# A change to a kernel

A Trainium2 kernel in Tile. Each change is traced through the code before it is run; then its result is given, and at the end why.

## The inputs

From the reference program:

~~~python
D_MODEL = 1024
BATCH = 1
SEQ = 512
DEPTH = 1
CHUNK = 64
N_HEADS = 8
HEAD_DIM = 64
ATTN_WIDTH = N_HEADS * HEAD_DIM
N_IDX_HEADS = 4
IDX_DIM = 64
TOPK_MAX = 256
Q_BLOCK = 128
POOL_WINDOWS = (2, 4, 8, 16)
N_POOL_GROUPS = 4
POOL_WIDTH = 512
POOL_GROUP = POOL_WIDTH // N_POOL_GROUPS
N_BRANCHES = 2
PEER_HEADS = 8
PEER_QDIM = 128
PEER_HALF = PEER_QDIM // 2
N_KEYS = 128
N_EXPERTS = N_KEYS * N_KEYS
PEER_TOPK = 16
TOKEN_BLOCK = 128
EPS = 1e-6
IN_SIZES = (ATTN_WIDTH, HEAD_DIM, HEAD_DIM, N_IDX_HEADS * IDX_DIM, IDX_DIM, N_IDX_HEADS, POOL_WIDTH, N_BRANCHES * D_MODEL)
IN_WIDTH = sum(IN_SIZES)
DEPTH_2 = 2
N_MIXERS = 2
PLE_DIM = 256
NEG_BIG = -1e30
A_HEADS = 16
A_KV_HEADS = 4
A_GROUP = A_HEADS // A_KV_HEADS
A_HEAD_DIM = D_MODEL // A_HEADS
A_WIDTH = A_HEADS * A_HEAD_DIM
A_KV_WIDTH = A_KV_HEADS * A_HEAD_DIM
A_IN = A_WIDTH + 2 * A_KV_WIDTH + A_WIDTH
WINDOW = 128
BLOCK = 128
B_HEADS = 16
B_NOPE = 64
B_ROPE = 32
B_VDIM = 64
B_WIDTH = B_HEADS * B_VDIM
def setup_inputs(seed=0):
    out = dict(first_inputs(seed))
    for name, value in second_inputs(seed + 1).items():
        if name != "x":
            out[name + "_2"] = value
    return out
def setup_inputs(seed=0):
    import zlib
    import numpy as np
    out = dict(_drawn_inputs(seed))
    spreads = {}
    factors = {'g_norm1': 4.342,
     'g_q': 8.0,
     'g_k': 8.0,
     'g_ik': 7.565,
     'g_norm2': 3.208,
     'norm_g_2': 4.573,
     'a_sink_2': 64.0,
     'b_q_norm_2': 8.0,
     'b_kv_norm_2': 8.0,
     'ple_norm_g_2': 14.509}
    for name, (base, spread) in spreads.items():
        noise = np.random.default_rng([zlib.crc32(name.encode()), seed]).standard_normal(out[name].shape)
        drawn = base * np.exp(spread * noise) if base else spread * noise
        out[name] = __import__('jax').numpy.asarray(drawn.astype(out[name].dtype))
    for name, factor in factors.items():
        out[name] = (out[name] * factor).astype(out[name].dtype)
    return out
~~~

## The kernel

This version passes the check below.

~~~python
from contextlib import ExitStack
import numpy as np
import concourse.bass as bass
import concourse.tile as tile
from concourse import mybir
from concourse._compat import with_exitstack
from concourse.masks import make_identity
FT = mybir.dt.float32
FR = mybir.dt.float32r
BF = mybir.dt.bfloat16
I32 = mybir.dt.int32
U32 = mybir.dt.uint32
AF = mybir.ActivationFunctionType
OP = mybir.AluOpType
AX = mybir.AxisListType
PSUM = bass.MemoryType.PSUM
P = 128
WB = 3
WS = 4
OT = 8
GB = 5
SPILL = 80
PACE = (60, 130, 66)
S = 512
NT = S // P
D = 1024
EPS = 1e-6
NEG = -1.0e30
MARK = -3.4028234663852886e38
LOW = -3.0e38
N_KEYS = 128
TOPK = 16
PH = 8
NSLOT = PH * TOPK
POOL_WINDOWS = (2, 4, 8, 16)
WIN = 128
A_HEADS = 16
B_HEADS = 16
B_SCALE = 96.0 ** -0.5
C_BAND = 0
C_DIST = C_BAND + 4 * 2 * P
C_WIN = C_DIST + 3 * P
C_COS = C_WIN + 3 * P
C_SIN = C_COS + NT * 16
C_J = C_SIN + NT * 16
C_N = C_J + 16
def shape_constants():
    c = np.zeros((P, C_N), np.float32)
    i = np.arange(P)
    band = np.zeros((4, 2, P, P), np.float32)
    first = np.zeros((4, P, P), np.float32)
    for g, w in enumerate(POOL_WINDOWS):
        d = i[None, :] - i[:, None]
        band[g, 0] = np.where((d >= 0) & (d < w), np.float32(1.0 / w), 0) - np.eye(P, dtype=np.float32)
        dp = d + P
        band[g, 1] = np.where((dp >= 0) & (dp < w), np.float32(1.0 / w), 0)
        cnt = np.minimum(i + 1, w).astype(np.float32)
        first[g] = np.where((d >= 0) & (d < w), (np.float32(1.0) / cnt)[None, :], 0) - np.eye(P, dtype=np.float32)
    c[:, C_BAND:C_DIST] = band.transpose(2, 0, 1, 3).reshape(P, -1)
    j = np.arange(3 * P)
    rel = (j[None, :] - P) - i[:, None]
    c[:, C_DIST:C_WIN] = np.abs(rel)
    c[:, C_WIN:C_COS] = np.where(np.abs(rel) <= WIN, 0.0, NEG)
    inv = (np.float32(10000.0) ** (-np.arange(16, dtype=np.float32) / np.float32(16))).astype(np.float32)
    ang = (np.arange(S, dtype=np.float32)[:, None] * inv[None, :]).astype(np.float32)
    cos, sin = np.cos(ang), np.sin(ang)
    c[:, C_COS:C_SIN] = cos.reshape(NT, P, 16).transpose(1, 0, 2).reshape(P, -1)
    c[:, C_SIN:C_J] = sin.reshape(NT, P, 16).transpose(1, 0, 2).reshape(P, -1)
    c[:, C_J:] = np.arange(16, dtype=np.float32)[None, :]
    rope = np.zeros((32, 2, S), np.float32)
    rope[:16, 0] = cos.T
    rope[16:, 0] = cos.T
    rope[:16, 1] = -sin.T
    rope[16:, 1] = sin.T
    rope = (rope * np.float32(B_SCALE)).astype(np.float32)
    return c, np.ascontiguousarray(first.transpose(1, 0, 2)), rope
@with_exitstack
def block_kernel(ctx: ExitStack, tc: tile.TileContext, A, out):
    nc = tc.nc
    dma = nc.sync.dma_start
    const = ctx.enter_context(tc.tile_pool(name="const", bufs=1))
    wpool = ctx.enter_context(tc.tile_pool(name="wpool", bufs=1))
    tmp = ctx.enter_context(tc.tile_pool(name="tmp", bufs=1))
    small = ctx.enter_context(tc.tile_pool(name="small", bufs=4))
    ps = ctx.enter_context(tc.tile_pool(name="ps", bufs=2, space=PSUM))
    dram = ctx.enter_context(tc.tile_pool(name="dram", bufs=1, space=bass.MemoryType.DRAM))
    def bcast(ap, n):
        return bass.AP(tensor=ap.tensor, offset=ap.offset, ap=[[0, P], [1, n]])
    c_sb = const.tile([P, 8], FT, name="c_sb")
    dma(c_sb, A["c"].rearrange("o (k p) -> p (o k)", p=P))
    x = const.tile([P, NT, D], FT, name="x")
    for t in range(NT):
        dma(x[:, t], A["x"].rearrange("b (t p) d -> p (b t) d", p=P)[:, t])
    ident = const.tile([P, P], FT, name="ident")
    make_identity(nc, ident)
    mhalf = const.tile([P, 16], FT, name="mhalf")
    nc.gpsimd.memset(mhalf, -0.5)
    def rinv(ss, n, width):
        m = small.tile([P, 16], FT, name="rv_m", tag="rv_m")
        r = small.tile([P, 16], FT, name="rv_r", tag="rv_r")
        nc.gpsimd.tensor_scalar(m[:, :n], ss, 1.0 / width, EPS, op0=OP.mult, op1=OP.add)
        nc.gpsimd.tensor_tensor(r[:, :n], m[:, :n], mhalf[:, :n], op=OP.pow)
        return r[:, :n]
    def row_r(src, width, junk):
        ss = small.tile([P, 1], FT, name="ss", tag="ss")
        nc.scalar.activation(junk[:, :width], src, AF.Square, accum_out=ss)
        return rinv(ss, 1, width)
    def to_fm(src, nk, act, t, k_at=0):
        hi, lo = act
        for k0 in range(0, nk, 4):
            n = min(4, nk - k0)
            p = ps.tile([P, 4, P], FT, name="tp", tag="tp")
            for k in range(n):
                nc.tensor.transpose(p[:, k], src[:, (k0 + k) * P:(k0 + k + 1) * P], ident)
            d = (slice(None), slice(k_at + k0, k_at + k0 + n), slice(t * P, (t + 1) * P))
            nc.scalar.activation(hi[d], p[:, :n], AF.Copy)
            nc.vector.tensor_sub(lo[d], p[:, :n], hi[d].bitcast(FT))
    def panel(W, k0, nk, n0, n, eng):
        raw = wpool.tile([P, 2, 512], FT, name="wraw", tag="wraw", bufs=WB)
        dma(raw[:, :nk, :n], W[k0 * P:(k0 + nk) * P, n0:n0 + n].rearrange("(k p) n -> p k n", p=P))
        hi = wpool.tile([P, 2, 512], FR, name="whi", tag="whi", bufs=WS)
        lo = wpool.tile([P, 2, 512], FR, name="wlo", tag="wlo", bufs=WS)
        nc.scalar.activation(hi[:, :nk, :n], raw[:, :nk, :n], AF.Copy)
        eng.tensor_sub(lo[:, :nk, :n], raw[:, :nk, :n], hi[:, :nk, :n].bitcast(FT))
        return [(hi[:, b, :n], lo[:, b, :n]) for b in range(nk)]
    def mm3(o, lh, ll, rh, rl, first, last):
        nc.tensor.matmul(o, lh, rh, start=first, stop=False)
        nc.tensor.matmul(o, lh, rl, start=False, stop=False)
        nc.tensor.matmul(o, ll, rh, start=False, stop=last)
    def linear(W, nk, n0, n, parts, product, evac, eng, by_part):
        accs, ws = {}, {}
        steps = [(k0, m) for k0 in range(0, nk, 2) for m in range(parts)]
        if by_part:
            steps.sort(key=lambda s: (s[1], s[0]))
        for k0, m in steps:
            if m not in accs:
                accs[m] = ps.tile([P, 512], FT, name="acc", tag="acc", bufs=4)
            if k0 not in ws:
                ws[k0] = panel(W, k0, min(2, nk - k0), n0, n, eng)
            for k, w in enumerate(ws[k0], k0):
                product(accs[m], m, k, w, k == 0, k == nk - 1)
            if by_part and k0 + 2 >= nk:
                evac(m, accs[m])
        if not by_part:
            for m in range(parts):
                evac(m, accs[m])
    def linear_tm(W, nk, n0, n, act, nt, evac, k_at=0, eng=nc.vector, by_part=False):
        def product(acc, t, k, w, first, last):
            s = (slice(None), k_at + k, slice(t * P, (t + 1) * P))
            mm3(acc[:, :n], act[0][s], act[1][s], w[0], w[1], first, last)
        linear(W, nk, n0, n, nt, product, lambda t, acc: evac(t, acc[:, :n]), eng, by_part)
    def linear_fm(W, nk, n0, n, act, nt, evac, k_at=0, eng=nc.vector, by_part=False):
        def product(acc, m, k, w, first, last):
            c = slice(m * P, (m + 1) * P)
            s = (slice(None), k_at + k, slice(0, nt * P))
            mm3(acc[:, :nt * P], w[0][:, c], w[1][:, c], act[0][s], act[1][s], first, last)
        linear(W, nk, n0, n, n // P, product, lambda m, acc: evac(m, acc[:, :nt * P]), eng, by_part)
    def fm_pair(pool, nk, nt):
        return (pool.tile([P, nk, nt * P], FR, name="fmh", tag="fmh"),
                pool.tile([P, nk, nt * P], FR, name="fml", tag="fml"))
    def gain(name, i, n):
        g = tmp.tile([P, D], FT, name="gain", tag="gain", bufs=2)
        dma(g[:, :n], bcast(A[name][i], n))
        return g[:, :n]
    gqk = const.tile([P, 3, 64], FT, name="gqk")
    dma(gqk[:, 0], bcast(A["g_q"][0], 64))
    dma(gqk[:, 1], bcast(A["g_k"][0], 64))
    dma(gqk[:, 2], bcast(A["g_ik"][0], 64))
    gk2 = const.tile([P, 64], FT, name="gk2")
    nc.vector.scalar_tensor_tensor(gk2, gqk[:, 0], 64.0 ** -0.5, gqk[:, 1], op0=OP.mult, op1=OP.mult)
    spool = const.tile([P, 4], FT, name="spool")
    dma(spool, A["s_pool"][0].rearrange("g d -> d g"))
    sink = const.tile([P, 16], FT, name="sink")
    dma(sink, bcast(A["a_sink_2"][0], 16))
    b1 = ExitStack()
    zp_ = b1.enter_context(tc.tile_pool(name="b1", bufs=1))
    att = b1.enter_context(tc.tile_pool(name="b1w", bufs=2))
    ada_d = dram.tile([48, P], FT, name="ada_d")
    c_b = tmp.tile([P, D], FT, name="c_b", tag="gain", bufs=2)
    dma(c_b, bcast(A["c"], D))
    vecs = zp_.tile([64, P], FT, name="vecs")
    dma(vecs[0:48], A["b_ada"][0].rearrange("(r p) -> r p", p=P))
    dma(vecs[48:56], A["g_norm1"][0].rearrange("(r p) -> r p", p=P))
    dma(vecs[56:64], A["g_norm2"][0].rearrange("(r p) -> r p", p=P))
    vcol = zp_.tile([P, 64], FT, name="vcol")
    p = ps.tile([P, 512], FT, name="tp", tag="tp")
    nc.tensor.transpose(p[:, 0:64], vecs, ident[:64, :64])
    nc.vector.tensor_copy(vcol, p[:, 0:64])
    nc.vector.tensor_scalar(vcol[:, 8:16], vcol[:, 8:16], 1.0, None, op0=OP.add)
    nc.vector.tensor_scalar(vcol[:, 32:40], vcol[:, 32:40], 1.0, None, op0=OP.add)
    def ada_piece(raw, part, k, col):
        at = part * 8 + k
        dma(raw, A["w_adaT"][at * P:(at + 1) * P])
        nc.vector.tensor_tensor_reduce(out=raw, in0=raw, in1=c_b, scale=1.0, scalar=vcol[:, at:at + 1],
                                       op0=OP.mult, op1=OP.add, accum_out=col)
    def do_ada(part, gain=False):
        col = small.tile([P, 8], FT, name="adac", tag="adac")
        for k in range(8):
            raw = wpool.tile([P, D], FT, name="wada", tag="wraw", bufs=WB)
            ada_piece(raw, part, k, col[:, k:k + 1])
        if gain:
            nc.vector.tensor_mul(col, col, vcol[:, 56:64])
        p = ps.tile([P, 512], FT, name="tp", tag="tp")
        nc.tensor.transpose(p[:8, 0:P], col, ident)
        row = small.tile([8, P], FT, name="adar", tag="adar", bufs=2)
        nc.vector.tensor_copy(row, p[:8, 0:P])
        dma(ada_d[part * 8:part * 8 + 8], row)
    def ada_row(part):
        g = tmp.tile([P, D], FT, name="gain", tag="gain", bufs=2)
        dma(g, ada_d[part * 8:part * 8 + 8].rearrange("(o k) p -> o (k p)", o=1).to_broadcast([P, D]))
        return g
    w_in = A["w_in"][0]
    act = fm_pair(zp_, 8, NT)
    zT = zp_.tile([P, 8, S], FT, name="zT", tag="gates")
    for t in range(NT):
        h = tmp.tile([P, D], FT, name="h", tag="h")
        r = row_r(x[:, t], D, h)
        nc.scalar.activation(h, x[:, t], AF.Copy, scale=r)
        for k0 in range(0, 8, 4):
            p = ps.tile([P, 4, P], FT, name="tp", tag="tp")
            for k in range(4):
                nc.tensor.transpose(p[:, k], h[:, (k0 + k) * P:(k0 + k + 1) * P], ident)
            nc.scalar.activation(zT[:, k0:k0 + 4, t * P:(t + 1) * P], p, AF.Copy)
    mod = zp_.tile([P, 8, 2], FT, name="mod")
    for k in range(8):
        for i in range(2):
            raw = zp_.tile([P, D], FT, name="wada", tag="w4", bufs=3)
            ada_piece(raw, 1 - i, k, mod[:, k, i:i + 1])
        nc.vector.tensor_mul(mod[:, k, 0:1], mod[:, k, 0:1], vcol[:, 48 + k:49 + k])
        nc.vector.tensor_scalar(zT[:, k], zT[:, k], mod[:, k, 0:1], mod[:, k, 1:2], op0=OP.mult, op1=OP.add)
        nc.scalar.activation(act[0][:, k], zT[:, k], AF.Copy)
        nc.vector.tensor_sub(act[1][:, k], zT[:, k], act[0][:, k].bitcast(FT))
    q_tm = zp_.tile([P, NT, 512], FT, name="q_tm")
    kv_tm = zp_.tile([P, NT, 452], FT, name="kv_tm")
    pool_tm = zp_.tile([P, NT, 512], FT, name="pool_tm")
    linear_tm(w_in, 8, 512, 452, act, NT, lambda t, p: nc.scalar.activation(kv_tm[:, t], p, AF.Copy))
    linear_tm(w_in, 8, 0, 512, act, NT, lambda t, p: nc.scalar.activation(q_tm[:, t], p, AF.Copy))
    qT = zp_.tile([P, 4, S], FT, name="qT")
    iqT = zp_.tile([P, 2, S], FT, name="iqT", tag="w4", bufs=3)
    kk = zp_.tile([P, 2, S], FT, name="kk", tag="w4", bufs=3)
    kT, ikT = kk[:, 0], kk[:, 1]
    iw = zp_.tile([P, NT, 4], FT, name="iw")
    for t in range(NT):
        sl = slice(t * P, (t + 1) * P)
        sq = att.tile([P, 512], FT, name="sq", tag="rel", bufs=1)
        nc.scalar.activation(sq, q_tm[:, t], AF.Square)
        ssq = small.tile([P, 16], FT, name="ssq", tag="ssq")
        nc.vector.reduce_sum(ssq[:, :8], sq.rearrange("p (h d) -> p h d", d=64), axis=AX.X)
        junk = tmp.tile([P, D], FT, name="h", tag="h")
        nc.scalar.activation(junk[:, :64], kv_tm[:, t, 0:64], AF.Square, accum_out=ssq[:, 8:9])
        nc.scalar.activation(junk[:, 64:128], kv_tm[:, t, 384:448], AF.Square, accum_out=ssq[:, 9:10])
        r = rinv(ssq[:, :10], 10, 64)
        qn = att.tile([P, 8, 64], FT, name="qn", tag="sc", bufs=3)
        nc.vector.tensor_mul(qn, q_tm[:, t].rearrange("p (h d) -> p h d", d=64),
                             r[:, 0:8, None].to_broadcast([P, 8, 64]))
        kn = att.tile([P, 2, 2, 64], FT, name="kn", tag="bias", bufs=1)
        for d in range(2):
            nc.vector.scalar_tensor_tensor(kn[:, 0, d], kv_tm[:, t, 0:64], r[:, 8:9], gk2, op0=OP.mult, op1=OP.mult)
            nc.vector.scalar_tensor_tensor(kn[:, 1, d], kv_tm[:, t, 384:448], r[:, 9:10], gqk[:, 2],
                                           op0=OP.mult, op1=OP.mult)
        p = ps.tile([P, 4, P], FT, name="tp", tag="tp")
        for k in range(2):
            nc.tensor.transpose(p[:, k], kn[:, k].rearrange("p a d -> p (a d)"), ident)
            nc.tensor.transpose(p[:, 2 + k], kv_tm[:, t, 128 + k * P:128 + (k + 1) * P], ident)
        nc.scalar.activation(kT[:, sl], p[:, 0], AF.Copy)
        nc.scalar.activation(ikT[:, sl], p[:, 1], AF.Copy)
        nc.scalar.activation(iqT[:, :, sl], p[:, 2:4], AF.Copy)
        p = ps.tile([P, 4, P], FT, name="tp", tag="tp")
        for k in range(4):
            nc.tensor.transpose(p[:, k], qn[:, 2 * k:2 * k + 2].rearrange("p a d -> p (a d)"), ident)
        nc.scalar.activation(qT[:, :, sl], p, AF.Copy)
        nc.vector.tensor_scalar(iw[:, t], kv_tm[:, t, 448:452], 1.0 / 16.0, None, op0=OP.mult)
    attn = q_tm
    for t in (1, 2, 3, 0):
        n = (t + 1) * P
        sl = slice(t * P, (t + 1) * P)
        bias = att.tile([P, S], FT, name="bias", tag="bias", bufs=1)
        if t == 0:
            nc.vector.memset(bias[:, :n], 0.0)
            nc.vector.memset(bias[0:64, 64:128], NEG)
        else:
            sc = att.tile([P, S], FT, name="sc", tag="sc", bufs=3)
            for h in range(4):
                lg = ps.tile([P, 512], FT, name="lg", tag="lg")
                b0 = (h % 2) * 64
                nc.tensor.matmul(lg[:, :n], iqT[b0:b0 + 64, h // 2, sl], ikT[b0:b0 + 64, :n], start=True, stop=True)
                rel = att.tile([P, S], FT, name="rel", tag="rel", bufs=1)
                nc.scalar.activation(rel[:, :n], lg[:, :n], AF.Relu)
                if h == 0:
                    nc.vector.tensor_scalar(sc[:, :n], rel[:, :n], iw[:, t, 0:1], 0.0, op0=OP.mult, op1=OP.add)
                else:
                    nc.vector.scalar_tensor_tensor(sc[:, :n], rel[:, :n], iw[:, t, h:h + 1], sc[:, :n],
                                                   op0=OP.mult, op1=OP.add)
            nc.vector.memset(sc[0:64, n - 64:n], LOW)
            for _ in range(16):
                m8 = small.tile([P, 8], FT, name="m8", tag="m8")
                nc.vector.max(out=m8, in_=sc[:, :n])
                nc.vector.match_replace(out=sc[:, :n], in_to_replace=m8, in_values=sc[:, :n], imm_value=MARK)
            nc.vector.tensor_scalar(bias[:, :n], sc[:, :n], MARK, NEG, op0=OP.not_equal, op1=OP.mult)
        for h in range(8):
            b0 = (h % 2) * 64
            lg = ps.tile([P, 512], FT, name="lg", tag="lg")
            nc.tensor.matmul(lg[:, :n], qT[b0:b0 + 64, h // 2, sl], kT[b0:b0 + 64, :n], start=True, stop=True)
            L = att.tile([P, S], FT, name="L")
            m = small.tile([P, 4], FT, name="m", tag="m")
            nc.vector.tensor_tensor_reduce(out=L[:, :n], in0=lg[:, :n], in1=bias[:, :n], scale=1.0, scalar=LOW,
                                           op0=OP.add, op1=OP.max, accum_out=m[:, 0:1])
            nc.vector.tensor_scalar(m[:, 1:2], m[:, 0:1], -1.0, None, op0=OP.mult)
            nc.scalar.activation(L[:, :n], L[:, :n], AF.Exp, bias=m[:, 1:2], accum_out=m[:, 2:3])
            p = ps.tile([P, 4, P], FT, name="tp", tag="tp")
            for b in range(t + 1):
                nc.tensor.transpose(p[:, b], L[:, b * P:(b + 1) * P], ident)
            pt = att.tile([P, 4, P], FT, name="pt")
            nc.scalar.activation(pt[:, :t + 1], p[:, :t + 1], AF.Copy)
            for b in range(t + 1):
                nc.tensor.matmul(lg[:, 0:64], pt[:, b], kv_tm[:, b, 64:128], start=b == 0, stop=b == t)
            nc.vector.reciprocal(m[:, 3:4], m[:, 2:3])
            nc.vector.tensor_scalar(attn[:, t, h * 64:(h + 1) * 64], lg[:, 0:64], m[:, 3:4], None, op0=OP.mult)
    linear_tm(w_in, 8, 964, 512, act, NT, lambda t, p: nc.scalar.activation(pool_tm[:, t], p, AF.Copy),
              eng=nc.gpsimd)
    gates = zp_.tile([P, NT, 2048], FT, name="gates", tag="gates")
    for j in range(4):
        linear_tm(w_in, 8, 1476 + j * 512, 512, act, NT,
                  lambda t, p, j=j: nc.scalar.activation(gates[:, t, j * 512:(j + 1) * 512], p, AF.Sigmoid),
                  eng=nc.gpsimd)
        do_ada((2, 4, 3, 5)[j], j == 1)
    band = zp_.tile([P, 4, 2, P], FT, name="band", tag="w4", bufs=3)
    dma(band.rearrange("p g c t -> p (g c t)"), A["cst"][:, C_BAND:C_DIST])
    fw = tmp.tile([P, 2, 4, P], FT, name="fw", tag="gain", bufs=2)
    first, wgrp = fw[:, 0], fw[:, 1]
    dma(first, A["first"])
    dma(wgrp, A["w_pool_grp"][0].rearrange("g c d -> c g d"))
    act2 = fm_pair(zp_, 8, NT)
    for t in range(NT):
        to_fm(attn[:, t], 4, act2, t)
    for g in range(4):
        gs = slice(g * P, (g + 1) * P)
        acc = ps.tile([P, 512], FT, name="acc", tag="acc", bufs=4)
        for t in range(NT):
            o = acc[:, t * P:(t + 1) * P]
            nc.tensor.matmul(o, pool_tm[:, t, gs], first[:, g] if t == 0 else band[:, g, 0], start=True, stop=t == 0)
            if t:
                nc.tensor.matmul(o, pool_tm[:, t - 1, gs], band[:, g, 1], start=False, stop=True)
        mx = att.tile([P, S], FT, name="mx", tag="rel", bufs=1)
        nc.vector.tensor_copy(mx, acc)
        acc2 = ps.tile([P, 512], FT, name="acc", tag="acc", bufs=4)
        nc.tensor.matmul(acc2, wgrp[:, g], mx, start=True, stop=True)
        mx2 = att.tile([P, S], FT, name="mx2", tag="sc", bufs=3)
        nc.scalar.activation(mx2, acc2, AF.Copy, scale=spool[:, g:g + 1])
        nc.scalar.activation(act2[0][:, 4 + g], mx2, AF.Copy)
        nc.vector.tensor_sub(act2[1][:, 4 + g], mx2, act2[0][:, 4 + g].bitcast(FT))
    def pooled(t, p, j):
        g = gates[:, t, D + j * 512:D + (j + 1) * 512]
        nc.vector.tensor_mul(g, g, p)
    def attended(t, p, j):
        g = gates[:, t, j * 512:(j + 1) * 512]
        nc.vector.tensor_mul(g, g, p)
        nc.gpsimd.tensor_add(g, g, gates[:, t, D + j * 512:D + (j + 1) * 512])
        to_fm(g, 4, act3, t, k_at=4 * j)
    for j in range(2):
        linear_tm(A["w_up_pool"][0], 4, j * 512, 512, act2, NT, lambda t, p, j=j: pooled(t, p, j), k_at=4)
    act3 = fm_pair(zp_, 8, NT)
    for j in range(2):
        linear_tm(A["w_up_attn"][0], 4, j * 512, 512, act2, NT, lambda t, p, j=j: attended(t, p, j))
    g1 = ada_row(2)
    def residual(t, p, j):
        tt = tmp.tile([P, 512], FT, name="res", tag="res", bufs=2)
        xs = x[:, t, j * 512:(j + 1) * 512]
        nc.vector.tensor_mul(tt, p, g1[:, j * 512:(j + 1) * 512])
        nc.gpsimd.tensor_add(xs, xs, tt)
    for j in range(2):
        linear_tm(A["w_out"][0], 8, j * 512, 512, act3, NT, lambda t, p, j=j: residual(t, p, j), by_part=j == 1)
    b1.close()
    NG = NT - 1
    TG = NG * P
    GT = 16
    HG = TG // GT
    G_d = dram.tile([HG, P, P, GT], FT, name="G_d")
    A_d = dram.tile([P, P, TG], FT, name="A_d")
    u_rows, v_rows = A["peer_u"][0], A["peer_v"][0]
    m1 = ExitStack()
    mz = m1.enter_context(tc.tile_pool(name="mz", bufs=1))
    h20 = mz.tile([P, D], FT, name="h20")
    h2T = fm_pair(mz, 8, NT)
    idx0 = mz.tile([P, NSLOT], I32, name="idx0")
    gate0 = mz.tile([P, NSLOT], FT, name="gate0")
    act0 = mz.tile([P, NSLOT], FT, name="act0")
    y = mz.tile([P, D], FT, name="y")
    m2 = ExitStack()
    rz = m2.enter_context(tc.tile_pool(name="rz", bufs=1))
    rw = m2.enter_context(tc.tile_pool(name="rw", bufs=1))
    skT = rz.tile([P, PH, N_KEYS], FT, name="skT")
    dma(skT, A["subkeysT"])
    iota_t = rz.tile([P, P, OT], BF, name="iota_t")
    nc.gpsimd.iota(iota_t, pattern=[[1, P], [0, OT]], base=0, channel_multiplier=0, allow_small_or_imprecise_dtypes=True)
    iota = rz.tile([P, TOPK], BF, name="iota")
    nc.gpsimd.iota(iota, pattern=[[1, TOPK]], base=0, channel_multiplier=0, allow_small_or_imprecise_dtypes=True)
    sc_, sh_ = ada_row(4), ada_row(3)
    for t in range(NT):
        h = h20 if t == 0 else tmp.tile([P, D], FT, name="h", tag="h")
        r = row_r(x[:, t], D, h)
        nc.vector.scalar_tensor_tensor(h, x[:, t], r, sc_, op0=OP.mult, op1=OP.mult)
        nc.vector.tensor_add(h, h, sh_)
        to_fm(h, 8, h2T, t)
    q2T = [rz.tile([P, 4, S], FT, name="q2T", tag="stage", bufs=2) for _ in range(2)]
    for j in range(2):
        linear_fm(A["w_peer_q"][0], 8, j * 512, 512, h2T, NT,
                  lambda m, p, j=j: nc.scalar.activation(q2T[j][:, m], p, AF.Copy))
    NC1, NC2 = 4 * TOPK, (TOPK - 4) * 4
    NCD = NC1 + NC2
    def route(t):
        ts = rw.tile([P, 2, PH, TOPK], FT, name="ts", bufs=2)
        ti = rw.tile([P, 2, PH, TOPK], U32, name="ti", bufs=2)
        for h0 in range(0, PH, 4):
            for hf in range(2):
                lg = ps.tile([P, 512], FT, name="lg", tag="lg")
                b0 = hf * 64
                for h in range(4):
                    nc.tensor.matmul(lg[:, h * P:(h + 1) * P], q2T[h0 // 4][b0:b0 + 64, h, t * P:(t + 1) * P],
                                     skT[b0:b0 + 64, h0 + h], start=True, stop=True)
                for h in range(4):
                    s1 = lg[:, h * P:(h + 1) * P]
                    s2 = rw.tile([P, P], FT, name="s2", bufs=2)
                    a, b = ts[:, hf, h0 + h, 0:8], ts[:, hf, h0 + h, 8:16]
                    nc.vector.max(out=a, in_=s1)
                    nc.vector.max_index(out=ti[:, hf, h0 + h, 0:8], in_max=a, in_values=s1)
                    nc.vector.match_replace(out=s2, in_to_replace=a, in_values=s1, imm_value=MARK)
                    nc.vector.max(out=b, in_=s2)
                    nc.vector.max_index(out=ti[:, hf, h0 + h, 8:16], in_max=b, in_values=s2)
        tif = rw.tile([P, 2, PH, TOPK], BF, name="tif")
        nc.vector.tensor_copy(tif, ti)
        cand = rw.tile([P, PH, NCD], FT, name="cand")
        nc.vector.tensor_add(cand[:, :, 0:NC1].rearrange("p h (a b) -> p h a b", a=4),
                             ts[:, 0, :, 0:4, None].to_broadcast([P, PH, 4, TOPK]),
                             ts[:, 1, :, None, :].to_broadcast([P, PH, 4, TOPK]))
        nc.vector.tensor_add(cand[:, :, NC1:NCD].rearrange("p h (a b) -> p h a b", b=4),
                             ts[:, 0, :, 4:TOPK, None].to_broadcast([P, PH, TOPK - 4, 4]),
                             ts[:, 1, :, None, 0:4].to_broadcast([P, PH, TOPK - 4, 4]))
        bs = rw.tile([P, PH, TOPK], FT, name="bs")
        bp = rw.tile([P, PH, TOPK], U32, name="bp")
        for h in range(PH):
            s1 = cand[:, h]
            a, b = bs[:, h, 0:8], bs[:, h, 8:16]
            nc.vector.max(out=a, in_=s1)
            nc.vector.max_index(out=bp[:, h, 0:8], in_max=a, in_values=s1)
            nc.vector.match_replace(out=s1, in_to_replace=a, in_values=s1, imm_value=MARK)
            nc.vector.max(out=b, in_=s1)
            nc.vector.max_index(out=bp[:, h, 8:16], in_max=b, in_values=s1)
        bpf = bp.rearrange("p h s -> p (h s)")
        di = rw.tile([P, 4, NSLOT], U32, name="di")
        nc.vector.tensor_scalar(di[:, 0], bpf, 4, None, op0=OP.logical_shift_right)
        nc.vector.tensor_scalar(di[:, 1], bpf, 15, None, op0=OP.bitwise_and)
        nc.vector.tensor_scalar(di[:, 2], bpf, 2, None, op0=OP.logical_shift_right)
        nc.vector.tensor_scalar(di[:, 3], bpf, 3, None, op0=OP.bitwise_and)
        df = rw.tile([P, 4, NSLOT], BF, name="df")
        nc.vector.tensor_copy(df, di)
        late = rw.tile([P, NSLOT], BF, name="late")
        nc.vector.tensor_scalar(late, df[:, 0], 4.0, None, op0=OP.is_ge)
        abf = rw.tile([P, 2, NSLOT], BF, name="abf")
        nc.vector.scalar_tensor_tensor(df[:, 2], df[:, 2], -12.0, df[:, 0], op0=OP.add, op1=OP.subtract)
        nc.vector.tensor_sub(df[:, 3], df[:, 3], df[:, 1])
        nc.vector.tensor_mul(df[:, 2:4], df[:, 2:4], late[:, None, :].to_broadcast([P, 2, NSLOT]))
        nc.vector.tensor_add(abf, df[:, 0:2], df[:, 2:4])
        ii = rw.tile([P, 2, NSLOT], FT, name="ii")
        for hf in range(2):
            eq = rw.tile([P, NSLOT, TOPK], BF, name="eq", tag="oh", bufs=2)
            nc.vector.tensor_tensor(eq, abf[:, hf, :, None].to_broadcast([P, NSLOT, TOPK]),
                                    iota[:, None, :].to_broadcast([P, NSLOT, TOPK]), op=OP.is_equal)
            eq4 = eq.rearrange("p (h s) j -> p h s j", h=PH)
            nc.vector.tensor_mul(eq4, eq4, tif[:, hf, :, None, :].to_broadcast([P, PH, TOPK, TOPK]))
            nc.vector.reduce_sum(ii[:, hf], eq, axis=AX.X)
        ge = rw.tile([P, PH, TOPK], FT, name="ge")
        nc.vector.tensor_sub(ge, bs, bs[:, :, 0:1].to_broadcast([P, PH, TOPK]))
        nc.scalar.activation(ge, ge, AF.Exp)
        gs_ = small.tile([P, 16], FT, name="gs_", tag="gs_")
        nc.vector.reduce_sum(gs_[:, :8], ge, axis=AX.X)
        nc.vector.reciprocal(gs_[:, 8:16], gs_[:, :8])
        gt = gate0 if t == 0 else rw.tile([P, NSLOT], FT, name="gate")
        nc.vector.tensor_mul(gt.rearrange("p (h s) -> p h s", h=PH), ge, gs_[:, 8:16, None].to_broadcast([P, PH, TOPK]))
        return ii, gt
    eT = rz.tile([P, 2, TG], BF, name="eT")
    gT = rz.tile([P, 3, TG], BF, name="gT")
    def route_dense(t):
        ii, gt = route(t)
        sl = slice((t - 1) * P, t * P)
        p = ps.tile([P, 4, P], FT, name="tp", tag="tp")
        nc.tensor.transpose(p[:, 0], ii[:, 0], ident)
        nc.tensor.transpose(p[:, 1], ii[:, 1], ident)
        nc.tensor.transpose(p[:, 2], gt, ident)
        nc.scalar.activation(eT[:, :, sl], p[:, 0:2], AF.Copy)
        rest = rw.tile([P, P], FT, name="rest")
        nc.scalar.activation(gT[:, 0, sl], p[:, 2], AF.Copy)
        nc.vector.tensor_sub(rest, p[:, 2], gT[:, 0, sl])
        nc.scalar.activation(gT[:, 1, sl], rest, AF.Copy)
        nc.vector.tensor_sub(gT[:, 2, sl], rest, gT[:, 1, sl])
    def gate_matrix(g):
        stage = rz.tile([P, P, GT], FT, name="stage", tag="stage", bufs=2)
        for t0 in range(0, GT, OT):
            c = slice(g * GT + t0, g * GT + t0 + OT)
            oh = rw.tile([P, 4, P, OT], BF, name="oh", tag="oh", bufs=2)
            nc.vector.tensor_tensor(oh[:, 3], iota_t, eT[:, 1, None, c].to_broadcast([P, P, OT]), op=OP.is_equal)
            nc.vector.tensor_tensor(oh[:, 0], iota_t, eT[:, 0, None, c].to_broadcast([P, P, OT]), op=OP.is_equal)
            for i in (2, 1, 0):
                nc.vector.tensor_mul(oh[:, i], oh[:, 0], gT[:, i, None, c].to_broadcast([P, P, OT]))
            for h in range(0, OT, 4):
                p = ps.tile([P, 4, P], FT, name="tp", tag="tp")
                for i in range(4):
                    for k in range(3):
                        nc.tensor.matmul(p[:, i], oh[:, 3, :, h + i], oh[:, k, :, h + i], start=k == 0, stop=k == 2)
                nc.scalar.activation(stage[:, :, t0 + h:t0 + h + 4].rearrange("p i t -> p t i"), p, AF.Copy)
        dma(G_d[g], stage)
    def split(raw, eng):
        hi = wpool.tile([P, D], FR, name="whi", tag="whi", bufs=WS)
        lo = wpool.tile([P, D], FR, name="wlo", tag="wlo", bufs=WS)
        nc.scalar.activation(hi, raw, AF.Copy)
        eng.tensor_sub(lo, raw, hi.bitcast(FT))
        return hi, lo
    def experts_in(b, av, tag, bufs, eng):
        raw = wpool.tile([P, D], FT, name="wraw", tag="wraw", bufs=WB)
        dma(raw, A["uT"][b])
        hi, lo = split(raw, eng)
        acc = ps.tile([P, 512], FT, name=tag, tag=tag, bufs=bufs)
        for k in range(8):
            c = slice(k * P, (k + 1) * P)
            mm3(acc[:, :TG], hi[:, c], lo[:, c], h2T[0][:, k, P:], h2T[1][:, k, P:], k == 0, k == 7)
        nc.scalar.activation(av, acc[:, :TG], AF.Gelu)
    gp = m1.enter_context(tc.tile_pool(name="gp", bufs=1, side="right"))
    def gather(src, s):
        g = gp.tile([P, D], FT, name="g", bufs=GB)
        tc.keep_in_program_order(nc.gpsimd.indirect_dma_start(
            out=g, out_offset=None, in_=src, in_offset=bass.IndirectOffsetOnAxis(ap=idx0[:, s:s + 1], axis=0)))
        return g
    def gathered(i):
        if i < NSLOT:
            g = gather(u_rows, i)
            nc.vector.tensor_tensor_reduce(out=g, in0=g, in1=h20, scale=1.0, scalar=0.0,
                                           op0=OP.mult, op1=OP.add, accum_out=act0[:, i:i + 1])
            if i == NSLOT - 1:
                nc.scalar.activation(act0, act0, AF.Gelu)
                nc.vector.tensor_mul(act0, act0, gate0)
            return
        s = i - NSLOT
        g = gather(v_rows, s)
        if s == 0:
            nc.vector.tensor_scalar(y, g, act0[:, 0:1], None, op0=OP.mult)
        else:
            nc.vector.scalar_tensor_tensor(y, g, act0[:, s:s + 1], y, op0=OP.mult, op1=OP.add)
    ii, _ = route(0)
    nc.vector.scalar_tensor_tensor(idx0, ii[:, 0], float(N_KEYS), ii[:, 1], op0=OP.mult, op1=OP.add)
    todo = [(route_dense, t) for t in range(1, NT)] + [(gate_matrix, g) for g in range(HG)]
    n_todo = len(todo)
    turn = 0
    for b in range(SPILL):
        while todo and len(todo) * (SPILL - 4) >= n_todo * (SPILL - 4 - b):
            f, i = todo.pop(0)
            f(i)
        av = gp.tile([P, TG], FT, name="av", bufs=2)
        experts_in(b, av, "acc", 4, nc.gpsimd)
        dma(A_d[b], av)
        while turn < PACE[0] * (b + 1) // SPILL:
            gathered(turn)
            turn += 1
    assert not todo
    m2.close()
    dz = m1.enter_context(tc.tile_pool(name="dz", bufs=2))
    ya = [ps.tile([P, 512], FT, name="acc", tag="acc", bufs=4) for _ in range(4)]
    ya += [ps.tile([P, 512], FT, name="tp", tag="tp") for _ in range(2)]
    def experts_out(b, at, gt, first, last):
        raw = wpool.tile([P, D], FT, name="wraw", tag="wraw", bufs=WB)
        paced(raw, v_rows[b * P:(b + 1) * P])
        hi, lo = split(raw, nc.vector if b < SPILL and b % 2 else nc.gpsimd)
        w = dz.tile([P, TG], FT, name="w")
        nc.vector.tensor_mul(w.rearrange("p (g t) -> p g t", g=HG), at.rearrange("p (g t) -> p g t", g=HG), gt)
        wh = dz.tile([P, TG], FR, name="wh")
        wl = dz.tile([P, TG], FR, name="wl")
        nc.scalar.activation(wh, w, AF.Copy)
        nc.vector.tensor_sub(wl, w, wh.bitcast(FT))
        for t in range(NG):
            c = slice(t * P, (t + 1) * P)
            for j in range(2):
                n = slice(j * 512, (j + 1) * 512)
                mm3(ya[t * 2 + j], wh[:, c], wl[:, c], hi[:, n], lo[:, n], first, last)
    order = list(range(SPILL, P)) + list(range(SPILL))
    ats, gts = {}, {}
    def paced(out, in_):
        tc.keep_in_program_order(dma(out, in_))
    def fetch_gates(n):
        if n < P:
            b = order[n] // 8 * 8
            if b not in gts:
                gts[b] = dz.tile([P, HG, 8, GT], FT, name="gm")
            c = slice(order[n] % 8 * HG // 8, (order[n] % 8 + 1) * HG // 8)
            paced(gts[b][:, c], G_d[c, :, b:b + 8].rearrange("g p i t -> p g i t"))
    def fetch(n):
        if n < P:
            b = order[n]
            ats[b] = dz.tile([P, TG], FT, name="am", bufs=4)
            if b < SPILL:
                paced(ats[b], A_d[b])
            else:
                experts_in(b, ats[b], "lg", 2, nc.vector)
    for n in range(8):
        fetch_gates(n)
    fetch(0)
    for n in range(P):
        fetch_gates(n + 8)
        fetch(n + 1)
        b = order[n]
        experts_out(b, ats.pop(b), gts[b // 8 * 8][:, :, b % 8], n == 0, n == P - 1)
        goal = PACE[0] + PACE[1] * (n + 1) // (P - SPILL) if b >= SPILL else \
            2 * NSLOT - PACE[2] * (SPILL - 1 - b) // SPILL
        while turn < goal:
            gathered(turn)
            turn += 1
    g2 = ada_row(5)
    for t in range(NG):
        for j in range(2):
            n = slice(j * 512, (j + 1) * 512)
            tt = tmp.tile([P, 512], FT, name="res", tag="res", bufs=2)
            nc.vector.tensor_mul(tt, ya[t * 2 + j], g2[:, n])
            nc.gpsimd.tensor_add(x[:, t + 1, n], x[:, t + 1, n], tt)
    nc.vector.tensor_mul(y, y, g2)
    nc.gpsimd.tensor_add(x[:, 0], x[:, 0], y)
    m1.close()
    b2 = ctx.enter_context(tc.tile_pool(name="b2", bufs=1))
    def normed_fm(gname, i):
        g = gain(gname, i, D)
        aT = fm_pair(b2, 8, NT)
        for t in range(NT):
            h = tmp.tile([P, D], FT, name="h", tag="h")
            r = row_r(x[:, t], D, h)
            nc.vector.scalar_tensor_tensor(h, x[:, t], r, g, op0=OP.mult, op1=OP.mult)
            to_fm(h, 8, aT, t)
        return aT
    def add_x(t, p, j):
        xs = x[:, t, j * 512:(j + 1) * 512]
        nc.vector.tensor_add(xs, xs, p)
    def out_proj(W, o_tm, z_tm):
        aT = fm_pair(b2, 8, NT)
        for t in range(NT):
            nc.vector.tensor_mul(o_tm[:, t], o_tm[:, t], z_tm[:, t])
            to_fm(o_tm[:, t], 8, aT, t)
        for j in range(2):
            linear_tm(W, 8, j * 512, 512, aT, NT, lambda t, p, j=j: add_x(t, p, j), by_part=j == 1)
    def ple(i):
        with tc.tile_pool(name=f"ple{i}", bufs=1) as pool:
            ple_in(i, pool)
    def ple_in(i, pool):
        pT = pool.tile([P, 2, S], FT, name="pT")
        dma(pT, A["pT"][i].rearrange("(k p) s -> p k s", p=P))
        pf = (pool.tile([P, 2, S], FR, name="pfh"), pool.tile([P, 2, S], FR, name="pfl"))
        nc.scalar.activation(pf[0], pT, AF.Copy)
        nc.vector.tensor_sub(pf[1], pT, pf[0].bitcast(FT))
        aT = normed_fm("ple_norm_g_2", i)
        for j in range(2):
            sg = {}
            def ev1(t, p):
                sg[t] = pool.tile([P, 512], FT, name="sg", tag="sg", bufs=4)
                nc.scalar.activation(sg[t], p, AF.Sigmoid)
            def ev2(t, p, j=j):
                nc.vector.tensor_mul(sg[t], sg[t], p)
                xs = x[:, t, j * 512:(j + 1) * 512]
                nc.gpsimd.tensor_add(xs, xs, sg[t])
            linear_tm(A["ple_w_gate_2"][i], 8, j * 512, 512, aT, NT, ev1)
            linear_tm(A["ple_w_2"][i], 2, j * 512, 512, pf, NT, ev2)
    l0 = ExitStack()
    lz = l0.enter_context(tc.tile_pool(name="l0", bufs=1))
    lw = l0.enter_context(tc.tile_pool(name="l0w", bufs=2))
    dist = lz.tile([P, 2, 3 * P], FT, name="dist")
    dma(dist.rearrange("p a n -> p (a n)"), A["cst"][:, C_DIST:C_COS])
    uT = normed_fm("norm_g_2", 0)
    Wa = A["a_w_in_2"][0]
    qA = lz.tile([P, 8, S], FT, name="qA")
    kA = lz.tile([P, 4, S], FT, name="kA")
    vA = lz.tile([P, NT, 256], FT, name="vA")
    zA = lz.tile([P, NT, D], FT, name="zA")
    oA = lz.tile([P, NT, D], FT, name="oA")
    def evac_ka(m, p):
        for a in range(2):
            for d in range(2):
                nc.scalar.activation(kA[d * 64:(d + 1) * 64, 2 * m + a], p[a * 64:(a + 1) * 64], AF.Copy, scale=0.125)
    linear_fm(Wa, 8, 1024, 256, uT, NT, evac_ka)
    linear_tm(Wa, 8, 1280, 256, uT, NT, lambda t, p: nc.scalar.activation(vA[:, t], p, AF.Copy))
    for j in range(2):
        linear_fm(Wa, 8, j * 512, 512, uT, NT,
                  lambda m, p, j=j: nc.scalar.activation(qA[:, j * 4 + m], p, AF.Copy))
    for j in range(2):
        linear_tm(Wa, 8, 1536 + j * 512, 512, uT, NT,
                  lambda t, p, j=j: nc.scalar.activation(zA[:, t, j * 512:(j + 1) * 512], p, AF.Silu))
    for h in range(A_HEADS):
        abias = lw.tile([P, 3 * P], FT, name="abias")
        nc.vector.scalar_tensor_tensor(abias, dist[:, 0], -(2.0 ** (-8.0 * (h + 1) / 16.0)), dist[:, 1],
                                       op0=OP.mult, op1=OP.add)
        b0 = (h % 2) * 64
        sm = small.tile([P, 3, NT], FT, name="sm3", tag="sm3")
        o = ps.tile([P, 512], FT, name="acc", tag="acc", bufs=4)
        for t in range(NT):
            sl = slice(t * P, (t + 1) * P)
            b_lo, b_hi = max(0, t - 1), min(NT - 1, t + 1)
            nb = b_hi - b_lo + 1
            n = nb * P
            c0 = (b_lo - (t - 1)) * P
            lg = ps.tile([P, 512], FT, name="lg", tag="lg")
            nc.tensor.matmul(lg[:, :n], qA[b0:b0 + 64, h // 2, sl], kA[b0:b0 + 64, h // 4, b_lo * P:(b_hi + 1) * P],
                             start=True, stop=True)
            L = lw.tile([P, 3 * P], FT, name="L", bufs=3)
            m = small.tile([P, 1], FT, name="m", tag="m")
            nc.vector.tensor_tensor_reduce(out=L[:, :n], in0=lg[:, :n], in1=abias[:, c0:c0 + n], scale=1.0,
                                           scalar=sink[:, h:h + 1], op0=OP.add, op1=OP.max, accum_out=m)
            nm = sm[:, 0, t:t + 1]
            nc.vector.tensor_scalar(nm, m, -1.0, None, op0=OP.mult)
            nc.scalar.activation(L[:, :n], L[:, :n], AF.Exp, bias=nm, accum_out=sm[:, 1, t:t + 1])
            p = ps.tile([P, 4, P], FT, name="tp", tag="tp")
            for b in range(nb):
                nc.tensor.transpose(p[:, b], L[:, b * P:(b + 1) * P], ident)
            pt = lw.tile([P, 3, P], FT, name="pt", bufs=3)
            nc.scalar.activation(pt[:, :nb], p[:, :nb], AF.Copy)
            for b in range(nb):
                nc.tensor.matmul(o[:, t * 64:(t + 1) * 64], pt[:, b],
                                 vA[:, b_lo + b, (h // 4) * 64:(h // 4 + 1) * 64], start=b == 0, stop=b == nb - 1)
        es = sm[:, 2]
        nc.scalar.activation(es, sm[:, 0], AF.Exp, bias=sink[:, h:h + 1])
        nc.vector.tensor_add(es, es, sm[:, 1])
        nc.vector.reciprocal(es, es)
        nc.vector.tensor_mul(oA[:, :, h * 64:(h + 1) * 64], o[:, :NT * 64].rearrange("p (t d) -> p t d", d=64),
                             es[:, :, None].to_broadcast([P, NT, 64]))
    out_proj(A["a_w_out_2"][0], oA, zA)
    l0.close()
    ple(0)
    l1 = ExitStack()
    lz = l1.enter_context(tc.tile_pool(name="l1", bufs=1))
    lw = l1.enter_context(tc.tile_pool(name="l1w", bufs=2))
    uT = normed_fm("norm_g_2", 1)
    Wb = A["b_w_in_2"][0]
    oB = lz.tile([P, NT, D], FT, name="oB")
    cq, ck = oB[:, :, 0:384], oB[:, :, 384:672]
    zB = lz.tile([P, NT, D], FT, name="zB")
    cs_ = lz.tile([P, 2, NT * 16], FT, name="cs_")
    dma(cs_.rearrange("p a n -> p (a n)"), A["cst"][:, C_COS:C_J])
    linear_tm(Wb, 8, 384, 288, uT, NT, lambda t, p: nc.scalar.activation(ck[:, t], p, AF.Copy))
    linear_tm(Wb, 8, 0, 384, uT, NT, lambda t, p: nc.scalar.activation(cq[:, t], p, AF.Copy))
    for j in range(2):
        linear_tm(Wb, 8, 672 + j * 512, 512, uT, NT,
                  lambda t, p, j=j: nc.scalar.activation(zB[:, t, j * 512:(j + 1) * 512], p, AF.Silu))
    cT = fm_pair(b2, 8, NT)
    rope = lz.tile([P, 2, S], FT, name="rope")
    krT = rope[0:32, 0]
    gq = gain("b_q_norm_2", 0, 384)
    gk = gain("b_kv_norm_2", 0, 256)
    for t in range(NT):
        sl = slice(t * P, (t + 1) * P)
        r = row_r(ck[:, t, 0:256], 256, tmp.tile([P, D], FT, name="h", tag="h"))
        nc.vector.scalar_tensor_tensor(ck[:, t, 0:256], ck[:, t, 0:256], r, gk, op0=OP.mult, op1=OP.mult)
        to_fm(ck[:, t, 0:256], 2, cT, t, k_at=3)
        cs, sn = cs_[:, 0, t * 16:t * 16 + 16], cs_[:, 1, t * 16:t * 16 + 16]
        x1, x2 = ck[:, t, 256:272], ck[:, t, 272:288]
        kr = lw.tile([P, 32], FT, name="kr")
        k2 = lw.tile([P, 32], FT, name="k2")
        nc.vector.tensor_mul(kr[:, 0:16], x1, cs)
        nc.vector.tensor_mul(kr[:, 16:32], x1, sn)
        nc.vector.tensor_mul(k2[:, 0:16], x2, sn)
        nc.vector.tensor_mul(k2[:, 16:32], x2, cs)
        nc.vector.tensor_sub(kr[:, 0:16], kr[:, 0:16], k2[:, 0:16])
        nc.vector.tensor_add(kr[:, 16:32], kr[:, 16:32], k2[:, 16:32])
        p = ps.tile([P, 4, P], FT, name="tp", tag="tp")
        nc.tensor.transpose(p[:32, 0], kr, ident)
        nc.scalar.activation(krT[:, sl], p[:32, 0], AF.Copy)
        r = row_r(cq[:, t], 384, tmp.tile([P, D], FT, name="h", tag="h"))
        nc.vector.scalar_tensor_tensor(cq[:, t], cq[:, t], r, gq, op0=OP.mult, op1=OP.mult)
        to_fm(cq[:, t], 3, cT, t)
    vB = lz.tile([P, NT, D], FT, name="vB")
    dma(rope[64:96], A["rope"])
    dma(rope[96:128], A["rope"])
    for j in range(2):
        linear_tm(A["b_w_v"][0], 2, j * 512, 512, cT, NT,
                  lambda t, p, j=j: nc.vector.tensor_copy(vB[:, t, j * 512:(j + 1) * 512], p), k_at=3)
    def evac_k(kB, m, p):
        for a in range(2):
            nc.scalar.activation(kB[0:64, 2 * m + a], p[a * 64:(a + 1) * 64], AF.Copy)
    def evac_q(qB, m, p):
        nc.scalar.activation(qB[0:64, m], p[0:64], AF.Copy, scale=B_SCALE)
        t1 = lw.tile([P, S], FT, name="t1", bufs=1)
        nc.vector.tensor_mul(t1[64:96], p[64:96], rope[64:96, 0])
        nc.vector.tensor_mul(qB[64:96, m], p[96:128], rope[96:128, 1])
        nc.gpsimd.tensor_add(qB[64:96, m], qB[64:96, m], t1[64:96])
    for j in range(4):
        kB = lw.tile([96, 4, S], FT, name="kB")
        qB = lw.tile([96, 4, S], FT, name="qB")
        for m in range(4):
            nc.gpsimd.tensor_copy(kB[64:96, m], krT)
        linear_fm(A["b_w_k"][0], 2, j * 256, 256, cT, NT, lambda m, p: evac_k(kB, m, p), k_at=3)
        linear_fm(A["b_w_q"][0], 3, j * 512, 512, cT, NT, lambda m, p: evac_q(qB, m, p))
        for m in range(4):
            h = 4 * j + m
            sm = small.tile([P, 2, NT], FT, name="sm2", tag="sm2")
            o = ps.tile([P, 512], FT, name="acc", tag="acc", bufs=4)
            for t in range(NT):
                lg = ps.tile([P, 512], FT, name="lg", tag="lg")
                nc.tensor.matmul(lg, qB[:, m, t * P:(t + 1) * P], kB[:, m], start=True, stop=True)
                nm = small.tile([P, 1], FT, name="nm1", tag="nm1")
                nc.vector.tensor_reduce(nm, lg, axis=AX.X, op=OP.max, negate=True)
                L = lw.tile([P, S], FT, name="L")
                nc.scalar.activation(L, lg, AF.Exp, bias=nm, accum_out=sm[:, 0, t:t + 1])
                p = ps.tile([P, 4, P], FT, name="tp", tag="tp")
                for b in range(NT):
                    nc.tensor.transpose(p[:, b], L[:, b * P:(b + 1) * P], ident)
                pt = lw.tile([P, 4, P], FT, name="pt")
                nc.vector.tensor_copy(pt, p)
                for b in range(NT):
                    nc.tensor.matmul(o[:, t * 64:(t + 1) * 64], pt[:, b], vB[:, b, h * 64:(h + 1) * 64],
                                     start=b == 0, stop=b == NT - 1)
            nc.vector.reciprocal(sm[:, 1], sm[:, 0])
            nc.vector.tensor_mul(oB[:, :, h * 64:(h + 1) * 64], o[:, :NT * 64].rearrange("p (t d) -> p t d", d=64),
                                 sm[:, 1, :, None].to_broadcast([P, NT, 64]))
    out_proj(A["b_w_out_2"][0], oB, zB)
    l1.close()
    ple(1)
    g = gain("final_norm_g_2", 0, D)
    for t in range(NT):
        h = tmp.tile([P, D], FT, name="h", tag="h")
        r = row_r(x[:, t], D, h)
        nc.vector.scalar_tensor_tensor(h, x[:, t], r, g, op0=OP.mult, op1=OP.mult)
        dma(out.rearrange("b (t p) d -> p (b t) d", p=P)[:, t], h)
def laid_out(inputs):
    f = {n: np.asarray(v) for n, v in inputs.items()}
    a = {n: f[n] for n in (
        "x", "c", "b_ada", "g_norm1", "w_in", "g_q", "g_k", "g_ik", "w_pool_grp", "s_pool", "w_up_attn",
        "w_up_pool", "w_out", "g_norm2", "w_peer_q", "peer_u", "peer_v", "norm_g_2", "a_w_in_2", "a_sink_2",
        "a_w_out_2", "b_w_in_2", "b_q_norm_2", "b_kv_norm_2", "b_w_out_2", "ple_w_2", "ple_norm_g_2",
        "ple_w_gate_2", "final_norm_g_2")}
    a["w_adaT"] = f["w_ada"][0].T
    a["uT"] = f["peer_u"][0].reshape(P, P, 8, P).transpose(0, 3, 2, 1).reshape(P, P, D)
    sk = f["peer_subkeys"][0]
    a["subkeysT"] = sk.transpose(1, 3, 0, 2).reshape(P, PH, N_KEYS)
    a["pT"] = f["p_2"][:, 0].transpose(0, 2, 1)
    wq = f["b_w_qb_2"].reshape(1, 384, B_HEADS, 96)
    a["b_w_q"] = np.concatenate([wq, wq[..., 80:96], wq[..., 64:80]], axis=-1).reshape(1, 384, B_HEADS * 128)
    wk = f["b_w_kvb_2"].reshape(1, 256, B_HEADS, 128)
    a["b_w_k"] = wk[..., :64].reshape(1, 256, B_HEADS * 64)
    a["b_w_v"] = wk[..., 64:].reshape(1, 256, B_HEADS * 64)
    a["cst"], a["first"], a["rope"] = shape_constants()
    return a
def kernel(**inputs):
    import concourse.bacc as _bacc
    from concourse.bass_utils import run_bass_kernel_spmd as _run
    nc = _bacc.Bacc("TRN2", target_bir_lowering=False, num_devices=1)
    arrays, aps = {}, {}
    for name, a in laid_out(inputs).items():
        a = np.ascontiguousarray(a)
        arrays[f"in_{name}_dram"] = a
        aps[name] = nc.dram_tensor(f"in_{name}_dram", a.shape, mybir.dt.from_np(a.dtype), kind="ExternalInput").ap()
    aps["final_norm_g_2"] = aps["final_norm_g_2"].rearrange("(o d) -> o d", o=1)
    o = nc.dram_tensor("out_0_dram", (1, S, D), FT, kind="ExternalOutput").ap()
    with tile.TileContext(nc) as tc:
        block_kernel(tc, aps, o)
    r = _run(nc, [arrays], core_ids=[0])
    return r.results[0]["out_0_dram"]
~~~

## The check

Each version is built for the chip and then run in the instruction-level simulator with its race detector on. The run must end, and the outputs must be finite and agree with the reference within bounds. A version can fail by a data race, a semaphore race, a deadlock, NaN or inf, wrong values, a read of memory that it has not written, or a refusal by the build. The simulator fills memory that was never written with NaN and refuses most reads of bytes that still belong to an earlier tile. Tile gives a tile its slot at its first write; tiles of one tag take their slots in the order in which the code first writes them, while other ready work may be reordered; a deadlock over slots is found when the kernel is built.

## Change 1, to the kernel above

~~~diff
--- before.py
+++ after.py
@@ -19,6 +19,7 @@
 WS = 4
 OT = 8
 GB = 5
+AHEAD = 5
 SPILL = 80
 PACE = (60, 130, 66)
 S = 512
@@ -599,11 +600,11 @@
                 paced(ats[b], A_d[b])
             else:
                 experts_in(b, ats[b], "lg", 2, nc.vector)
-    for n in range(8):
+    for n in range(AHEAD):
         fetch_gates(n)
     fetch(0)
     for n in range(P):
-        fetch_gates(n + 8)
+        fetch_gates(n + AHEAD)
         fetch(n + 1)
         b = order[n]
         experts_out(b, ats.pop(b), gts[b // 8 * 8][:, :, b % 8], n == 0, n == P - 1)
~~~

### Trace

1. The diff in order.
 - Hunk 1 adds the constant `AHEAD = 5`, with no memory of its own.
 - Hunk 2a changes the prologue from `for n in range(8)` to `range(AHEAD)`, so five calls of `fetch_gates` precede the loop. It touches the `gm` tiles of pool `dz` (`bufs=2`) and DMA reads of `G_d`.
 - Hunk 2b changes `fetch_gates(n + 8)` to `fetch_gates(n + AHEAD)` in the loop. It touches the same tiles and their order against `experts_out`.

2. What one call moves. TG = 3·128 = 384, GT = 16, HG = 24. The tile is `dz.tile([P, HG, 8, GT], FT, name="gm")`, 24·8·16·4 = 12,288 bytes per partition. The call writes `gts[b][:, c]` with `c = slice(order[n] % 8 * HG // 8, (order[n] % 8 + 1) * HG // 8)`. Since HG/8 = 3, a call with order[n] % 8 = r fills g from 3r to 3r+2, for all eight i. One call therefore fills an eighth of the tile along g, not one expert block.

3. What one consumer reads. `experts_out(b, ats.pop(b), gts[b // 8 * 8][:, :, b % 8], ...)` passes every g from 0 to 23 at one i. Inside, `nc.vector.tensor_mul(w.rearrange("p (g t) -> p g t", g=HG), at.rearrange(...), gt)` reads all 24 rows of g. So the first consumer of a group needs all eight calls of that group.

4. First trips. `order` begins 80, 81, ..., 127, then 0 to 79; as 80 is a multiple of 8, order[n] % 8 = n % 8. The prologue runs calls 0 to 4, covering g 0 to 14 of gts[80]. Trip n = 0 then runs `fetch_gates(5)`, covering g 15 to 17. `experts_out(80, ...)` follows and reads g 0 to 23. Are g 18 to 23 written earlier anywhere? The only writer of `gm` is the `paced(gts[b][:, c], ...)` line. Call 6 (g 18 to 20) is issued in trip 1 and call 7 (g 21 to 23) in trip 2. At trip 0, six rows of 16 floats per partition have no writer before the read.

5. Could scheduling rescue the order? Tile derives dependencies from the order in which accesses are written: the multiply at trip 0 precedes call 6, so the later DMA is a write after a read and must wait for it. `keep_in_program_order` on the DMAs does not move call 6 ahead either. The read is premature on every schedule.

6. What do the unwritten bytes hold? `dz` opens after `m2.close()`, which released `rz` and `rw`, where `iota_t`, `stage`, `oh` and others lived. The bytes are thus likely to have belonged to an earlier tile, and the simulator refuses such a read; bytes never touched would be NaN. The exact address is not printed, but both cases are a read of memory this tile has not written.

7. Passing arithmetic for comparison: with 8, the prologue covers calls 0 to 7, exactly one group, and at trip n call n + 8 is one whole group ahead. Eight is thus the group size, not just a prefetch depth.

8. Middle trip, n = 8: the loop has issued calls up to 13, so gts[88] has r = 0 to 5, and g 18 to 23 are again missing. Last group, n = 120: calls up to 125 are issued, with 126 and 127 missing. Trips 2 to 7 of each group have every row.

9. Does the slot rotation break? Group 0 takes a slot at call 0, group 1 at call 8 in trip 3, group 2 at call 16 in trip 11. Group 0's last reader is trip 7, already written before call 16, so the third tile waits on readers that do not depend on it. No cycle appears through the two `gm` slots.

10. Might a late call stall the ordered DMA stream into a hang? Call 6 waits for trip 0's multiply, which needs `ats[80]` and the six earlier DMAs, plus `wraw` traffic issued before it. None of those follow call 6, so this wait ends.

11. Bounds and space: `if n < P` guards n + 5 up to 132, and no tile grows or is added, so neither offers a separate fault.

12. Weighing: the premature read at trip 0 is certain and comes first. It should be refused as a read of rows not yet written in `gm`, before wrong sums in `ya` could reach the output; NaN would be the alternative only if the read were let through.

Verdict before the run: it reads memory that it has not written, or goes out of bounds (chance of passing: 2 in 100).

### Result

The version read memory that it had not written, or went out of bounds.

~~~text
RuntimeError: Attempt to read data for sbuf tensor gm_8819 (id: 1084) accessed memory that's potentially conflicting with
  - stage_8327 (line 498, id: 1035)
~~~

## Trying a fix

Step 4 found it: rows g 18 to 23 of the first `gm` tile, here `gm_8819`, are unwritten when trip 0 reads them. `stage_8327` is an earlier holder of such bytes. All HG rows must arrive by each group's sixth call, which six shares of four supply with `AHEAD` kept.

~~~diff
--- before.py
+++ after.py
@@ -587,9 +587,9 @@
         tc.keep_in_program_order(dma(out, in_))
     def fetch_gates(n):
-        if n < P:
+        if n < P and order[n] % 8 <= AHEAD:
             b = order[n] // 8 * 8
             if b not in gts:
                 gts[b] = dz.tile([P, HG, 8, GT], FT, name="gm")
-            c = slice(order[n] % 8 * HG // 8, (order[n] % 8 + 1) * HG // 8)
+            c = slice(order[n] % 8 * HG // (AHEAD + 1), (order[n] % 8 + 1) * HG // (AHEAD + 1))
             paced(gts[b][:, c], G_d[c, :, b:b + 8].rearrange("g p i t -> p g i t"))
     def fetch(n):
~~~

Calls r = 0 to 5 now write rows 4r to 4r + 3, and call 5 of every group precedes that group's first `experts_out`. Calls 6 and 7 write nothing. No tile grows. Call 16, in trip 11, still takes the third tile's slot after trip 7 has read the first. The remaining risk is a wait cycle in the ordered DMA stream caused by the later calls, which looks small. Chance of passing: 93 in 100.

The patched version passed the check.

The run confirms that all 24 rows reach each `gm` tile before its first reader and that the ordered stream ends; the patched version was not run on a chip. The patch cures the fault and keeps `AHEAD = 5`. It gives up the even spread: six calls carry four rows each, two carry none, and a group's last four rows are issued in the trip that first reads them.

## Why change 1 failed

The rule, from the code and the message, is that for most reads, such as this multiply's, a tile's bytes must be written through that tile before an instruction reads them. Each `fetch_gates(n)` call writes a share of g, while every consumer reads all of g at one i. The lines before the change were protected by `range(8)` and `n + 8`, which kept the calls a whole group ahead of the reader.

On a chip g 18 to 23 of the group's first block, and g 21 to 23 of its second, would be multiplied by what the slot held before, such as `stage`, instead of their gates, so wrong sums would follow; the code settles this.

The trace in hindsight. Step 4 decided it, and step 8's counts hold too: call 13 at trip 8, call 125 at trip 120. Step 6 left open whether the bytes had belonged to an earlier tile; the message settles that with `stage`, one of the tiles it listed.

Step 10's view of call 6 in the failing version was not run, since the read fails first. The patched version issues no DMA in call 6, so its pass shows only that its own ordered stream ends. It also agrees with step 9 on the rotation of the two slots.

To carry over. When a change shortens a prefetch distance, compare what one fetch call writes with what one consumer reads: if a consumer spans slices from several calls, the distance must cover them all before the first read.
